# A change to a kernel

A Trainium2 kernel in raw Bass. Each change is traced through the code before it is run; then its result is given, and at the end why.

## The inputs

From the reference program:

~~~python
D_MODEL = 2048
BATCH = 1
SEQ = 128
DEPTH = 2
DEC_BATCH = 1
DEC_SEQ = 256
PAST_LEN = 128
GRID_W = 64
HEAD_DIM = 128
A_Q_HEADS = 8
A_KV_HEADS = 2
B_HEADS = 8
A_WIDTH = A_Q_HEADS * HEAD_DIM
A_KV_WIDTH = A_KV_HEADS * HEAD_DIM
B_WIDTH = B_HEADS * HEAD_DIM
L0_WIDTH = A_WIDTH + B_WIDTH
L0_IN = A_WIDTH + 2 * A_KV_WIDTH + 3 * B_WIDTH + L0_WIDTH
NA_WIN_H = 8
NA_WIN_W = 16
MLA_HEADS = 16
Q_LORA = 512
KV_LORA = 512
QK_NOPE = 128
QK_ROPE = 64
V_DIM = 128
L1_WIDTH = MLA_HEADS * V_DIM
L1_IN = Q_LORA + KV_LORA + QK_ROPE + L1_WIDTH
Q_BLOCK = 128
ROPE_THETA = 10000.0
EPS = 1e-6
NEG_INF = -1e30
kernel_name = 'hybrid_diffusion_prefix_step'
_drawn_inputs = setup_inputs
def setup_inputs(seed: int = 0) -> dict:
    key = jax.random.key(seed)
    ks = jax.random.split(key, 28)
    f32 = jnp.float32
    def nrm(k, shape, scale=1.0):
        return jax.random.normal(k, shape, f32) * scale
    def gain(k, n):
        return 1.0 + 0.05 * jax.random.normal(k, (n,), f32)
    D = D_MODEL
    return {
        'x_prompt': nrm(ks[0], (BATCH, SEQ, D)),
        'x_sample': nrm(ks[1], (DEC_BATCH, DEC_SEQ, D)),
        'cache_l0_a_k': nrm(ks[2], (DEC_BATCH, PAST_LEN, A_KV_HEADS, HEAD_DIM)),
        'cache_l0_a_v': nrm(ks[3], (DEC_BATCH, PAST_LEN, A_KV_HEADS, HEAD_DIM)),
        'cache_l0_b_k': nrm(ks[4], (DEC_BATCH, PAST_LEN, B_HEADS, HEAD_DIM)),
        'cache_l0_b_v': nrm(ks[5], (DEC_BATCH, PAST_LEN, B_HEADS, HEAD_DIM)),
        'cache_l1_ckv': nrm(ks[6], (DEC_BATCH, PAST_LEN, KV_LORA)),
        'cache_l1_krope': nrm(ks[7], (DEC_BATCH, PAST_LEN, QK_ROPE)),
        'c': nrm(ks[8], (DEC_BATCH, D)),
        'c_ctx': nrm(ks[9], (D,)),
        'l0_norm': gain(ks[10], D),
        'l0_ada_w': nrm(ks[11], (D, 3 * D), 0.5 * D ** -0.5),
        'l0_ada_b': nrm(ks[12], (3 * D,), 0.02),
        'l0_w_in': nrm(ks[13], (D, L0_IN), D ** -0.5),
        'l0_q_norm': gain(ks[14], HEAD_DIM),
        'l0_k_norm': gain(ks[15], HEAD_DIM),
        'l0_rpb': nrm(ks[16], (B_HEADS, 2 * NA_WIN_H - 1, 2 * NA_WIN_W - 1), 0.2),
        'l0_w_out': nrm(ks[17], (L0_WIDTH, D), L0_WIDTH ** -0.5),
        'l1_norm': gain(ks[18], D),
        'l1_ada_w': nrm(ks[19], (D, 3 * D), 0.5 * D ** -0.5),
        'l1_ada_b': nrm(ks[20], (3 * D,), 0.02),
        'l1_w_in': nrm(ks[21], (D, L1_IN), D ** -0.5),
        'l1_q_a_norm': gain(ks[22], Q_LORA),
        'l1_w_q_b': nrm(ks[23], (Q_LORA, MLA_HEADS * (QK_NOPE + QK_ROPE)), Q_LORA ** -0.5),
        'l1_kv_a_norm': gain(ks[24], KV_LORA),
        'l1_w_kv_b': nrm(ks[25], (KV_LORA, MLA_HEADS * (QK_NOPE + V_DIM)), KV_LORA ** -0.5),
        'l1_w_out': nrm(ks[26], (L1_WIDTH, D), L1_WIDTH ** -0.5),
        'final_norm': gain(ks[27], D),
    }
def setup_inputs(seed=0):
    import zlib
    import numpy as np
    out = dict(_drawn_inputs(seed))
    spreads = {}
    factors = {'cache_l0_a_k': 8.0,
     'cache_l0_a_v': 8.0,
     'cache_l0_b_k': 38.88,
     'cache_l0_b_v': 32.144,
     'cache_l1_ckv': 5.829,
     'cache_l1_krope': 8.0,
     'l0_q_norm': 8.0,
     'l0_rpb': 64.0,
     'l1_q_a_norm': 8.0,
     'l1_w_q_b': 2.676}
    for name, (base, spread) in spreads.items():
        noise = np.random.default_rng([zlib.crc32(name.encode()), seed]).standard_normal(out[name].shape)
        drawn = base * np.exp(spread * noise) if base else spread * noise
        out[name] = __import__('jax').numpy.asarray(drawn.astype(out[name].dtype))
    for name, factor in factors.items():
        out[name] = (out[name] * factor).astype(out[name].dtype)
    return out
~~~

## The kernel

This version passes the check below. Parts that the changes do not touch are left out, as marked.

~~~python
from contextlib import ExitStack
import numpy as np
import concourse.bass as bass
from concourse import mybir
F32 = mybir.dt.float32
F32R = mybir.dt.float32r
ALU = mybir.AluOpType
ACT = mybir.ActivationFunctionType
X = mybir.AxisListType.X
P = 128
D = 2048
KT = D // P
CH = 512
NT = 3
TOK = NT * P
KEYS = 4 * P
# ... lines 17 to 20 left out
ROPE = 64
BESIDE = P // 4
OWN = P + BESIDE
NEAR = P + OWN
SLOT = 1024
SPC = KT * CH // SLOT
KPS = SLOT // CH
RAW_RING, HI_RING, ADA_RING = 6, 3, 7
ADA_PAIRS = 5
V_RING, P_RING = 3, 4
SHARED = 2
V_GATE = KT - SHARED
SUMS = [(4, 0), (4, 1), (3, 0), (3, 1)]
SLICES = KT // KPS
HALVES = 2 * KT
EPS = 1e-6
# ... lines 37 to 42 stand in the diff
PAIR_UNITS = 2 * NT
N_A, N_B, N_OUT, N_GATE, N_H = 2, 2, D // CH, D // CH, 4
EARLY = 12
LAST = 3
Y_CUT = D // 2
W_KV = 0
W_QA = W_KV + SPC
W_A = W_QA + SPC
W_B = W_A + N_A * 2 * SPC
W_O0 = W_B + (N_B * 4 - 1) * SPC
W_QL = W_O0 + N_OUT * SPC
W_KR = W_QL + 2 * SPC
W_G = W_KR + 1
# ... lines 56 to 72 left out
T_A_PER = 1 + GROUP + UNITS
T_B_PER = 2 * GROUP + UNITS
# ... lines 75 to 107 left out
def need(eng, sem, count):
    if count > 0:
        eng.wait_ge(sem, count)
# ... lines 111 to 117 left out
        self.before = Pair(index - 1) if index > 0 else None
# ... lines 119 to 122 left out
        self.eng, self.sem, self.k = eng, sem, 0
# ... lines 124 to 130 left out
def build(nc, t_in, t_out):
    ctx = ExitStack()
    with ctx:
        top = [(nc.sbuf_base + 63) // 64 * 64]
        def sb(name, shape, dt=F32, at=None):
            size = int(np.prod(shape[1:])) * 4
            offset = top[0] if at is None else at
            if at is None:
                top[0] += (size + 31) // 32 * 32
            return nc.alloc_sbuf_tensor_at(name, [P] + list(shape[1:]), dt, offset=offset)
        def sem(name):
            return ctx.enter_context(nc.semaphore(name))
        hi_at = top[0]
        act_hi = sb("act_hi", [P, KT, TOK], F32R)
        act_h = sb("act_h", [P, KT, TOK], F32, at=hi_at)
        lo_at = top[0]
        act_lo = sb("act_lo", [P, KT, TOK], F32R)
        act_f = sb("act_f", [P, KT, TOK], F32, at=lo_at)
# ... lines 149 to 154 left out
        w_hi = sb("w_hi", [P, HI_RING, SLOT], F32R)
        ada_at = top[0]
        ada = sb("ada", [P, ADA_RING, SLOT])
        p_ring, v_ring = ada[:, 0:P_RING], ada[:, P_RING:P_RING + V_RING]
        gate_acc = sb("gate_acc", [P, 2, 2, SLOT], F32, at=ada_at)
        gate_ring = sb("gate_ring", [P, V_RING, SLOT], F32, at=ada_at + 4 * SLOT * 4)
        gate_bc = sb("gate_bc", [P, 2, D], F32, at=ada_at)
        fnorm = sb("fnorm", [P, D], F32, at=ada_at + 2 * D * 4)
        w_hi_ql = sb("w_hi_ql", [P, LAST, SLOT], F32R, at=ada_at + 2 * D * 4)
        ckv_hi = sb("ckv_hi", [P, 4, KEYS], F32R, at=ada_at)
        ckv_lo = sb("ckv_lo", [P, 4, KEYS], F32R, at=ada_at + 4 * KEYS * 4)
        qn_hi = sb("qn_hi", [P, 4, TOK], F32R, at=ada_at + 8 * KEYS * 4)
        qn_lo = sb("qn_lo", [P, 4, TOK], F32R, at=ada_at + 8 * KEYS * 4 + 4 * TOK * 4)
# ... lines 168 to 175 stand in the diff
        prob = sb("prob", [P, 3, 3 * P])
        probT = sb("probT", [P, 2, 3 * P])
        rows = sb("rows", [P, 6, CH])
        bias_at = top[0]
        bias_room = sb("bias_room", [P, 4, CH])
# ... lines 181 to 186 stand in the diff
        krT = sb("krT", [P, KEYS], at=bias_at + 2 * CH * 4)
        krows = sb("krows", [P, 4, 2, ROPE], at=bias_at + (2 * CH + KEYS) * 4)
        late_at = top[0]
        swapped = sb("swapped", [P, CH])
        kcache = swapped
        cos0 = sb("cos0", [P, 2, HEAD]); sin0 = sb("sin0", [P, 2, HEAD])
        cos1 = sb("cos1", [P, 2, ROPE]); sin1 = sb("sin1", [P, 2, ROPE])
        ident = sb("ident", [P, P])
        gain_q = sb("gain_q", [P, HEAD]); gain_k = sb("gain_k", [P, HEAD])
        vec = sb("vec", [P, 6 * KT])
        vecT = vec[:, 0:4 * KT].rearrange("p (a k) -> p a k", a=4)
        ada_bias = vec[:, 4 * KT:6 * KT]
        half_tanh = sb("half_tanh", [P, 2, KT])
# ... lines 200 to 207 left out
        bias_acc = sb("bias_acc", [P, 2, 2, CH], F32, at=bias_at)
# ... lines 209 to 212 left out
        spare_k = sb("spare_k", [P, 2, 2, CH], F32, at=kT_at)
        spare_q = sb("spare_q", [P, 2, CH], F32, at=qT_at)
# ... lines 215 to 217 left out
        ada_pair += [sb("ada_bias_room", [P, 2 * SLOT], at=bias_at)[:], sb("ada_key_room", [P, 2 * SLOT], at=kT_at)[:]]
# ... lines 219 to 225 left out
        AD = bank("ada_bank")
        S = [bank("scores0"), bank("scores1")]
        TB = bank("turned")
        OB = bank("attended")
        BX = [S[0], S[1], TB, OB]
# ... lines 231 to 234 left out
        hi_ready = sem("hi_ready")
        batch_hi = sem("batch_hi"); batch_low = sem("batch_low")
        lo_ready = sem("lo_ready")
        w_used = sem("w_used")
        ada_used = sem("ada_used")
        p_in = [sem(f"p_in{i}") for i in range(P_RING)]; p_used = sem("p_used"); spare_used = sem("spare_used")
        spare_in = sem("spare_in")
        v_in = [sem(f"v_in{i}") for i in range(V_RING)]; v_used = sem("v_used")
        gv_in = [sem(f"gv_in{i}") for i in range(V_RING)]; gv_used = sem("gv_used")
        column_set = sem("column_set"); summed = sem("summed")
        rows_free = sem("rows_free")
        slice_copied = sem("slice_copied")
        rows_zero = sem("rows_zero")
# ... lines 248 to 254 stand in the diff
        s_done = sem("s_done"); mx_ready = sem("mx_ready"); p_ready = sem("p_ready")
        pv_done = sem("pv_done"); o_done = sem("o_done")
        v_own = sem("v_own")
        ss_ready = sem("ss_ready"); ms_ready = sem("ms_ready"); rstd_ready = sem("rstd_ready")
        xn_ready = sem("xn_ready")
        gate_done = sem("gate_done")
        tanh_ready = sem("tanh_ready"); silu_ready = sem("silu_ready")
        x_in = [sem(f"x_in{i}") for i in range(NT)]
        const_in = sem("const_in"); late_in = sem("late_in"); vec_in = sem("vec_in"); ident_in = sem("ident_in"); rows_in = sem("rows_in")
        set_up = sem("set_up")
        kvn_ready = sem("kvn_ready"); qn_ready = sem("qn_ready"); group_copied = sem("group_copied")
        cache_in = sem("cache_in"); kc_in = sem("kc_in"); vc_in = sem("vc_in")
        bias_in = sem("bias_in"); bias_ready = sem("bias_ready")
# ... lines 268 to 327 left out
        def _(sp):
            def load_w(w):
                need(sp, w_used, w + 1 - RAW_RING)
                r = w % RAW_RING
                sp.dma_start(w_raw[:, r, :], t_in["w_all"][w])\
                    .then_inc(raw_in[r], 16)
            def load_ada(q):
                need(sp, ada_used, 2 * (q + 1 - ADA_PAIRS))
                sp.dma_start(ada_pair[q % ADA_PAIRS], t_in["ada_first"][q]).then_inc(ada_in[q % ADA_PAIRS], 16)
            sp.dma_start(vec[:], t_in["vectors"]).then_inc(vec_in, 16)
            sp.dma_start(u[:, 0, :], t_in["x_prompt"][0]).then_inc(x_in[0], 16)
            for t in range(2):
                sp.dma_start(u[:, 1 + t, :], t_in["x_sample"][0, t * P:(t + 1) * P, :])\
# ... lines 341 to 350 left out
            def load_visit(q):
                for i in range(VISIT):
                    p = VISIT * q + i
                    need(sp, p_used, p + 1 - P_RING)
                    sp.dma_start(p_ring[:, p % P_RING, :], t_in["ada_all"][p])\
                        .then_inc(p_in[p % P_RING], 16)
            def load_spare():
                for n, place in enumerate(spare):
                    sp.dma_start(place, t_in["ada_all"][3 * HALVES + n]
                                 .rearrange("p (g n) -> p g n", g=2)).then_inc(spare_in, 16)
            def load_sum(v):
# ... lines 362 to 364 left out
                sp.dma_start(v_ring[:, v % V_RING, :], t_in["ada_all"][at]).then_inc(v_in[v % V_RING], 16)
            def load_gate_sum(v):
                need(sp, gv_used, v + 1 - V_RING)
                at = 3 * HALVES + 2 * (KT - V_GATE + v % V_GATE) + v // V_GATE
                sp.dma_start(gate_ring[:, v % V_RING, :], t_in["ada_all"][at]).then_inc(gv_in[v % V_RING], 16)
# ... lines 370 to 402 left out
        def _(pe):
# ... lines 404 to 415 left out
            def chunk_slot(w, j, m, made=None, banks=G, depth=NT, tiles=range(NT)):
# ... lines 417 to 420 left out
                for t in tiles:
# ... lines 422 to 424 left out
                    rows_t = slice(t * P, (t + 1) * P)
# ... lines 426 to 436 left out
            def slot_tile(w, j, t):
                need(pe, lo_ready, w + 1)
                rows_t = slice(t * P, (t + 1) * P)
# ... lines 440 to 549 left out
            def gather_slice(e):
                need(pe, slice_copied, e + 1)
                need(pe, t_free, T_M + e)
                turn(TB, [rows[:, e % 2, b * P:(b + 1) * P] for b in range(4)]).then_inc(t_done, 1)
# ... lines 554 to 566 left out
            def turn_in(tau, parts):
                need(pe, t_free, tau)
                turn(TB, parts).then_inc(t_done, 1)
            def token_blocks(rows_, col):
                return [rows_[:, t, col:col + P] for t in range(NT)]
            def out_tile(x, w, m, piece):
                j = piece // NT
                chunk_slot(w + j, j, m, (x_free, x), tiles=[piece % NT])
            def finish_turned_chunk(x, w, m, first, o_all, t_all):
                chunk_slot(w + first, first, m, (x_free, x))
                pe.wait_ge(o_done, o_all)
                pe.wait_ge(t_free, t_all)
                for k in range(EARLY, KT):
                    turn_out(x + k, token_blocks(u, k * P))
                for j in range(first + 1, SPC):
                    chunk_slot(w + j, j, m, (x_free, x))
# ... lines 583 to 592 stand in the diff
                if t == 0:
                    last = pe.matmul(s[:, 0:P], query, kT[:, h, 0:P], start=True, stop=True)
                elif t == 1:
                    last = pe.matmul(s[:, 0:NEAR], query, kT[:, h, P:P + NEAR], start=True, stop=True)
                else:
                    pe.matmul(s[:, 0:P], query, kT[:, h, P:2 * P], start=True, stop=True)
                    last = pe.matmul(s[:, P:NEAR], query, kT[:, h, 3 * P:3 * P + OWN], start=True, stop=True)
                last.then_inc(s_done, 1)
            def prob_turn(n, t, tau):
                need(pe, p_ready, n + 1)
                blocks = [prob[:, n % 3, b * P:(b + 1) * P] for b in range(1 if t == 0 else 3)]
                turn_in(tau, blocks)
            def attend(n, t, tau, values, latent=(1, 2, 3)):
                need(pe, t_free, tau + 1)
# ... lines 607 to 648 left out
            for i in range(N_A):
                m, tau, n0 = (M_A + i * (2 * NT)), (T_A + i * T_A_PER), (N_UA + i * UNITS)
                for j in range(SPC):
                    if j == SPC - 1:
                        need(pe, t_free, tau + 2)
# ... lines 654 to 668 left out
                def attend_a(n):
                    attend(n0 + n, n % NT, tau + (1 + GROUP + n), lambda kt: v_group[:, kt, :])
                for n in range(UNITS):
                    prob_turn(n0 + n, n % NT, tau + (1 + GROUP + n))
                    if n + 2 < UNITS:
                        if (n + 2) % NT == 0:
                            need(pe, t_free, tau + 2 + (n + 2) // NT)
# ... lines 676 to 684 left out
            for i in range(N_B):
                w0, m = W_B + i * 4 * SPC, (M_B + i * 4 * NT)
                tau, n0 = (T_B + i * T_B_PER), (N_UB + i * UNITS)
                for j in range(3 * SPC):
                    if j == 3 * SPC - 1:
                        need(pe, t_free, tau + 2 * GROUP)
# ... lines 691 to 702 left out
                    if SPC + 1 <= j < SPC + 5:
# ... lines 704 to 707 left out
                        turn_in(tau + (GROUP + h), [b[0], kcache[:, h * P:(h + 1) * P], b[1], b[2]])
                    if i == N_B - 1 and early_u0(j):
                        pe.wait_ge(o_done, n0)
                        pe.wait_ge(t_free, tau + 2 * GROUP)
# ... lines 712 to 714 left out
                def attend_b(n):
                    h = n // NT
                    attend(n0 + n, n % NT, tau + (2 * GROUP + n),
                           lambda kt: v4[:, kt, h * P:(h + 1) * P], (1, 2, 3) if n % NT == 1 else (1, 3, 2))
                for n in range(UNITS):
                    prob_turn(n0 + n, n % NT, tau + (2 * GROUP + n))
# ... lines 721 to 748 left out
            for k in range(KT):
                low = (AD[0:ROPE, 0:TOK], kr_pair[:, k, 0], act_lo[:, k, :])
                if k > 0:
                    pe.matmul(*low, start=False, stop=False)
                last = pe.matmul(AD[:, 0:TOK], kr_pair[:, k].rearrange("p s n -> p (s n)"), act_hi[:, k, :],
                                 start=(k == 0), stop=(k == KT - 1))
                if k == 0:
                    pe.matmul(*low, start=False, stop=False)
# ... lines 757 to 779 left out
            def rope_chunk(c):
# ... lines 781 to 783 left out
                for j in range(R_SLOTS):
# ... lines 785 to 787 left out
                    for t in range(NT):
                        if j == 0:
                            pe.wait_ge(evac, m + t + 1 - 4)
                        rows_t = slice(t * P, (t + 1) * P)
# ... lines 792 to 807 left out
            def pair_product(g, c):
# ... lines 809 to 820 left out
                cols = slice((c % 2) * P, (c % 2 + 1) * P)
                if c < 2:
                    last = product(bank_[:, 0:TOK], [((hi_[:, k, cols], lo_[:, k, cols]),
                                                      (qn_hi[:, k], qn_lo[:, k])) for k in range(4)])
                elif c < 4:
                    last = product(bank_[:], [((hi_[:, k, cols], lo_[:, k, cols]),
                                               (ckv_hi[:, k], ckv_lo[:, k])) for k in range(4)])
                else:
                    for n in range(2):
                        kt = 2 * (c - 4) + n
                        rows_t = slice(kt * P, (kt + 1) * P)
# ... lines 832 to 835 left out
            def score_pair(g, t):
# ... lines 837 to 840 left out
                rows_t = slice(t * P, (t + 1) * P)
                keys = slice(0, P) if t == 0 else slice(P, KEYS)
                width = P if t == 0 else 3 * P
                for h in range(2):
                    pe.matmul(S[h][:, 0:width], qT[:, 2 * g.parity + h, rows_t],
                              kT[:, 2 * g.parity + h, keys], start=True, stop=False)
                for h in range(2):
                    half = slice(ROPE * h, ROPE * (h + 1))
                    last = pe.matmul(S[h][:, 0:width], rope_rows(g.index)[half, rows_t], krT[half, keys],
                                     start=False, stop=True, tile_position=(ROPE * h, 0))
                last.then_inc(s_done, 2)
# ... lines 852 to 911 left out
        def _(act):
            copy = lambda out, in_, scale=1.0: act.activation(out, in_, ACT.Copy, scale=scale)
            def split_hi(w, width=SLOT):
                landed(act, raw_in, w)
                need(act, w_used, hi_free(w))
                if w == W_KR:
                    copy(kr_pair[:, :, 0], w_raw[:, w % RAW_RING, :].rearrange("p (k n) -> p k n", k=KT))\
                        .then_inc(hi_ready, 1)
                    return
                copy(hi_slot(w)[:, 0:width], w_raw[:, w % RAW_RING, 0:width])\
                    .then_inc(hi_ready, 1)
            def act_high(k):
                act.wait_ge(h_ready, k + 1)
                copy(act_hi[:, k, :], act_f[:, k, :]).then_inc(hhi, 1)
            def batch_high(b):
                t, q = BATCHES[b]
                rows_t, v = slice(t * P, (t + 1) * P), min(t, 1)
# ... lines 929 to 937 left out
                quad = slice(QUAD * q, QUAD * (q + 1))
                copy(act_hi[:, quad, rows_t], act_f[:, quad, rows_t]).then_inc(batch_hi, 1)
            def turned_high(x, out, width):
                need(act, x_done, x + 1)
                copy(out, bank_of(x)[:, 0:width]).then_inc(xhi, 1)
# ... lines 943 to 947 left out
            def evacuate(m, w, outs, scale=1.0, banks=G):
                for t, out in enumerate(outs):
                    tile_done(m, w, t)
                    copy(out, banks[t][:], scale).then_inc(evac, 1)
            def evacuate_gate(m, w, col, tiles=range(NT), banks=G):
                for t in tiles:
                    tile_done(m, w, t)
                    copy(u[:, t, col:col + CH], banks[t][:], 0.5)
                    act.activation(stage[1][:, t, :], banks[t][:], ACT.Tanh, scale=0.5).then_inc(evac, 1)
            def exponent(n, t, full=3 * P):
                width = P if t == 0 else full
                need(act, mx_ready, n + 1)
                need(act, pv_done, n - 2)
                need(act, o_done, n - 3)
                act.activation(prob[:, n % 3, 0:width], S[n % 2][:, 0:width], ACT.Exp,
                               bias=nmax[:, n % 4:n % 4 + 1],
                               accum_out=rsum[:, n % 4:n % 4 + 1]).then_inc(p_ready, 1)
# ... lines 965 to 970 stand in the diff
                copy_turned(tau, probT[:, n % 2, 0:width], width)
            def square_sums(rows_, sizes, at, width, before):
                for t, tile in enumerate(sizes):
                    if before + t > 0:
                        act.wait_ge(ss_ready, before + t)
                    act.activation(stage_flat[:, 0:width], rows_[:, tile, 0:width], ACT.Square,
                                   accum_out=ss[:, at + t:at + t + 1]).then_inc(ss_ready, 1)
            act.dma_start(ident[:], t_in["ident"]).then_inc(ident_in, 16)
            act.wait_ge(vec_in, 16)
            act.activation(half_tanh[:], vecT[:, 0:2, :], ACT.Tanh, scale=0.5).then_inc(tanh_ready, 1)
            for t in range(NT):
                act.wait_ge(x_in[t], 16)
                square_sums(u, [t], t, D, t)
            act.wait_ge(rstd_ready, 1)
            copy(u[:, 1, :], u[:, 1, :], rstd[:, 1:2]).then_inc(xn_ready, 1)
            def copy_slice(e):
                act.wait_ge(ada_used, SPC * (e + 1))
                need(act, t_done, T_M + e - 1)
                copy(rows[:, e % 2, :], AD[:]).then_inc(slice_copied, 1)
            def token_copies(tiles):
                for k in tiles:
                    act.wait_ge(x0_done, k + 1)
                    copy(act_f[:, k, :], QB[k % len(QB)][:, 0:TOK]).then_inc(x0_free[1], 1)
# ... lines 994 to 1019 left out
            for i in range(N_A):
                m, tau, n0 = (M_A + i * (2 * NT)), (T_A + i * T_A_PER), (N_UA + i * UNITS)
                for j in range(SPC):
                    w = (W_A + j + i * (2 * SPC))
                    if j == 0:
                        need(act, evac, m)
                        need(act, o_done, n0)
                        act.wait_ge(ms_ready, 2)
                        for t in range(NT):
                            act.activation(stage[1][:, t, :], stage[0][:, t, :], ACT.Square)\
                                .then_inc(ss_ready, 1)
                    if j == 1:
                        act.wait_ge(kvn_ready, 1)
                        act.wait_ge(cache_in, 32)
                        need(act, t_done, tau)
                        need(act, pv_done, n0)
                        copy(k_group, v4[:, :, slice(i * HEAD, i * HEAD + HEAD)]).then_inc(group_copied, 1)
# ... lines 1037 to 1052 stand in the diff
                        evacuate_gate(m, (W_A + SPC - 1 + i * (2 * SPC)), i * CH, [0, 1])
                    prob_copy(n0 + n, n % NT, tau + (1 + GROUP + n))
                    if n + 2 < UNITS:
                        exponent(n0 + (n + 2), (n + 2) % NT)
                    if n == 0:
                        evacuate_gate(m, (W_A + SPC - 1 + i * (2 * SPC)), i * CH, [2])
                    for j in beside(n):
                        w = (W_A + SPC + j + i * (2 * SPC))
                        if j == SPC - 1:
                            evacuate(m + NT, w, [stage[0][:, t, :] for t in range(NT)])
                        split_hi(w + 2)
            for i in range(N_B):
                m, tau = (M_B + i * 4 * NT), (T_B + i * T_B_PER)
                n0 = (N_UB + i * UNITS)
                for j in range(3 * SPC):
# ... lines 1068 to 1077 left out
                    if 2 <= j < 6:
                        copy_turned(tau + (j - 2), qT[:, j - 2, :], TOK)
                    if SPC + 2 <= j < SPC + 6:
                        h = j - SPC - 2
                        need(act, t_done, tau + GROUP + h + 1)
                        copy(kT[:, h, KEYS:KEYS + BESIDE], TB[:, 2 * P:2 * P + BESIDE], SC0)
                        copy_turned(tau + (GROUP + h), kT[:, h, 0:KEYS], KEYS, SC0)
                    split_hi(w + 2)
                    if i == N_B - 1:
                        for k in early_u0(j):
                            turned_high(X_U0 + k, act_hi[:, k, :], TOK)
                act.wait_ge(kb_out, 16 * (i + 1))
                need(act, t_done, tau + 2 * GROUP)
# ... lines 1091 to 1093 left out
                for n in range(UNITS):
                    if n == 0:
                        evacuate_gate(m + (2 * NT), w_gate, i * CH + N_A * CH, [0, 1])
                    prob_copy(n0 + n, n % NT, tau + (2 * GROUP + n))
# ... lines 1098 to 1108 left out
            def chunk_squares(i, res, sums, tiles=range(NT)):
                cols = slice(i * CH, i * CH + CH)
                for t in tiles:
                    need(act, res_done, res + t + 1)
                    need(act, ss_ready, sums + t)
                    act.activation(prob[:, 0:2, :].rearrange("p a n -> p (a n)")[:, 0:CH], u[:, t, cols],
                                   ACT.Square, accum_out=ss[:, slice(i * NT + t, i * NT + t + 1)])\
                        .then_inc(ss_ready, 1)
            def out_product(x, w, m, res, sums, chunks, first):
                split_hi(w + first + 2)
                for k in range(EARLY, KT):
                    turned_high((x + k), act_hi[:, k, :], TOK)
# ... lines 1121 to 1172 left out
            copy(krot, AD[:, 0:TOK]).then_inc(evac, 1)
# ... lines 1174 to 1179 left out
            for i in range(N_GATE):
                for j in range(SPC if i < N_GATE - 1 else SPC - 1):
                    if i == N_GATE - 1:
                        if j == 0:
                            act.wait_ge(rows_free, ROWS_0 + 5)
                        if j < 4:
                            turned_high(X_QN + j, qn_hi[:, j, :], TOK)
                        else:
                            turned_high(X_CKV + j - 4, ckv_hi[:, j - 4, :], KEYS)
# ... lines 1189 to 1191 left out
                if i == N_GATE - 1:
                    split_hi(last_w + 2)
                    evacuate_gate(M_G + i * NT, last_w, col, [0], gate_banks(i))
                    turned_high(X_CKV + 3, ckv_hi[:, 3, :], KEYS)
# ... lines 1196 to 1205 left out
            def rope_copy(index):
                act.wait_ge(x_done, X_R + index + 1)
                copy(rope_rows(index), bank_of(X_R + index)[:, 0:TOK]).then_inc(x_free, 1)
            def pair_out(g, c):
# ... lines 1210 to 1216 left out
                if c < 2:
                    copy(qT[:, h + c, :], bank_[:, 0:TOK], SC1).then_inc(evac, 1)
                elif c < 4:
                    copy(kT[:, h + c - 2, 0:KEYS], bank_[:]).then_inc(evac, 1)
                else:
                    copy(v4[:, 2 * (c - 4):2 * (c - 3), h * P:(h + 2) * P],
# ... lines 1223 to 1225 left out
            def pair_attention(g, following):
                for t in range(NT):
                    n = 2 * t
                    for k in early_u1(g, n):
                        turned_high(X_U1 + k, act_hi[:, k, :], TOK)
# ... lines 1231 to 1254 left out
            def scale_left(t):
# ... lines 1256 to 1258 left out
                copy(part, part, rstd[:, t:t + 1]).then_inc(y_left, 1)
# ... lines 1260 to 1270 left out
        def _(dve):
            own = Chain(dve, v_own)
            def split_lo(w, width=SLOT):
                need(dve, hi_ready, w + 1)
                r = w % RAW_RING
                if w == W_KR:
                    dve.tensor_tensor(kr_pair[:, :, 1], w_raw[:, r, :].rearrange("p (k n) -> p k n", k=KT),
                                      kr_pair[:, :, 0].bitcast(F32), ALU.subtract).then_inc(lo_ready, 1)
                    return
                dve.tensor_tensor(w_lo[:, r, 0:width], w_raw[:, r, 0:width],
                                  hi_slot(w)[:, 0:width].bitcast(F32), ALU.subtract).then_inc(lo_ready, 1)
            def modulate(k):
                for v, cols in ((0, slice(0, P)), (1, slice(P, TOK))):
                    last = dve.tensor_scalar(act_f[:, k, cols], act_f[:, k, cols], mod[:, 1, v, k:k + 1],
                                             mod[:, 0, v, k:k + 1], ALU.mult, ALU.add)
                last.then_inc(h_ready, 1)
            def act_low(k):
                dve.wait_ge(hhi, k + 1)
                dve.tensor_tensor(act_lo[:, k, :], act_f[:, k, :], act_hi[:, k, :].bitcast(F32),
                                  ALU.subtract).then_inc(hlo, 1)
            def batch_modulate(b):
                t, q = BATCHES[b]
                rows_t, v = slice(t * P, (t + 1) * P), min(t, 1)
# ... lines 1294 to 1300 left out
            def batch_lower(b):
                t, q = BATCHES[b]
                at = (slice(None), slice(QUAD * q, QUAD * (q + 1)), slice(t * P, (t + 1) * P))
                dve.wait_ge(batch_hi, b + 1)
                dve.tensor_tensor(act_lo[at], act_f[at], act_hi[at].bitcast(F32), ALU.subtract)\
                    .then_inc(batch_low, 1)
            def token_copies(tiles):
                for k in tiles:
                    dve.wait_ge(x0_done, k + 1)
                    dve.tensor_copy(act_f[:, k, :], QB[k % len(QB)][:, 0:TOK]).then_inc(x0_free[0], 1)
# ... lines 1311 to 1329 left out
            def modulation_slice(e):
                need(dve, t_done, T_M + e + 1)
                at = slice(KPS * e, KPS * (e + 1))
                out = mod[:, :, :, at]
                blocks = TB[:].rearrange("p (b g r) -> p b r g", b=4, g=4)[:, :, 0:2]
                dve.reduce_sum(gathered[:].rearrange("p (b v) -> p b v", b=4), blocks, X).then_inc(t_free, 1)
                need(dve, t_free, T_M + e + 1)
# ... lines 1337 to 1342 left out
            def add_rows(third_at, used, count):
                dve.wait_ge(used, count)
# ... lines 1345 to 1347 left out
            def add_sums(third_at, part, bank_, count):
                dve.wait_ge(summed, count)
                rows_at = rows[part, third_at, :]
                dve.tensor_tensor(rows_at, bank_[part, :], rows_at, ALU.add).then_inc(rows_free, 1)
            def add_third(n):
                add_sums(SUMS[2 * n][0], slice(None), AD, n + 1)
# ... lines 1354 to 1359 left out
            def part_product(at, v):
# ... lines 1361 to 1365 left out
                if v == 0:
                    landed(dve, v_in, at)
                    need(dve, v_used, at)
                    if at == V_MOVED[2]:
                        need(dve, t_done, T_B + T_B_PER + 2 * GROUP)
# ... lines 1371 to 1434 left out
                    own.sync()
                else:
                    last.then_inc(done, 1)
            def maximum(n, t, h=0, biased=False):
                width = P if t == 0 else NEAR if biased else 3 * P
                s = S[n % 2]
                need(dve, s_done, n + 1)
                need(dve, p_ready, n - 3)
                if biased and t > 0:
                    own.add(dve.tensor_tensor(s[:, P:NEAR], s[:, P:NEAR], bias[:, h, t - 1, :], ALU.add))
                    own.sync()
                dve.tensor_reduce(nmax[:, n % 4:n % 4 + 1], s[:, 0:width], X, ALU.max,
                                  negate=True).then_inc(mx_ready, 1)
# ... lines 1448 to 1453 stand in the diff
                copy_turned(tau, probT[:, n % 2, 0:width], width)
            def output(n, t, col):
                need(dve, p_ready, n + 1)
                own.add(dve.reciprocal(rinv[:, n % 4:n % 4 + 1], rsum[:, n % 4:n % 4 + 1]))
                own.sync()
                need(dve, pv_done, n + 1)
                at = u[:, t, col:col + P]
                dve.scalar_tensor_tensor(out=at, in0=OB[:, n % 4 * P:(n % 4 + 1) * P],
                                         scalar=rinv[:, n % 4:n % 4 + 1], in1=at,
                                         op0=ALU.mult, op1=ALU.mult).then_inc(o_done, 1)
            def finish_gate(m, gates, col, tiles=range(NT)):
                for t in tiles:
                    need(dve, evac, m + t + 1)
# ... lines 1467 to 1470 left out
            def turned_low(x, hi, out, width, high_at):
                dve.wait_ge(xhi, high_at + 1)
                dve.tensor_tensor(out, bank_of(x)[:, 0:width], hi.bitcast(F32), ALU.subtract)\
                    .then_inc(x_free, 1)
            def low_block(x, xh, k):
                turned_low(x + k, act_hi[:, k, :], act_lo[:, k, :], TOK, xh + k)
# ... lines 1477 to 1511 left out
            for first, counts in ((N_UA, (s_done, mx_ready, p_ready, pv_done, o_done)),
                                  (T_M, (t_done, t_free)), (RES_0, (res_done,)),
                                  (ROWS_0, (rows_free,))):
                for count in counts:
                    dve.memset(begun[:, columns:columns + 1], 0.0).then_inc(count, first)
# ... lines 1517 to 1558 left out
            for i in range(N_A):
                m, tau, n0 = (M_A + i * (2 * NT)), (T_A + i * T_A_PER), (N_UA + i * UNITS)
                for j in range(SPC):
                    if 1 <= j < 4:
                        split_lo(W_A + j + 2 + i * (2 * SPC))
                    x = [stage[0][:, t, :].rearrange("p (h d) -> p h d", h=GROUP) for t in range(NT)]
                    r = [spread(rstd[:, t * GROUP:(t + 1) * GROUP], [[1, GROUP], [0, HEAD]]) for t in range(NT)]
                    gains = spread(gain_q[:], [[0, GROUP], [1, HEAD]])
                    if j == 1:
                        need(dve, ss_ready, (3 * NT + i * NT))
                        own.add(dve.reduce_sum(ss[:, 0:NT * GROUP],
                                               stage[1].rearrange("p t (h d) -> p (t h) d", h=GROUP), X))
                        mean_squares(NT * GROUP, 1.0 / HEAD)
                        for t in range(2):
                            own.add(dve.tensor_tensor(x[t], x[t], gains, ALU.mult))
                        own.sync()
                        swap_halves(x[1], GROUP, HEAD, sin0[:, 0, :])
                        dve.wait_ge(rstd_ready, 2 + i + 1)
                        dve.tensor_tensor(x[0], x[0], r[0], ALU.mult).then_inc(qn_ready, 1)
                    if j == 2:
                        turn_halves(x[1], GROUP, HEAD, cos0[:, 0, :])
                        dve.tensor_tensor(x[1], x[1], r[1], ALU.mult).then_inc(qn_ready, 1)
                    if j == 3:
                        own.add(dve.tensor_tensor(x[2], x[2], gains, ALU.mult))
# ... lines 1583 to 1593 stand in the diff
                for n in range(UNITS):
                    if n + 2 < UNITS:
                        maximum(n0 + (n + 2), (n + 2) % NT)
                    if 1 <= n <= NT:
                        finish_gate(m, (0 + i * NT), i * CH, [n - 1])
                    if n > 0:
                        output(n0 + (n - 1), (n - 1) % NT, i * CH + (n - 1) // NT * P)
                    for j in beside(n):
                        split_lo(W_A + SPC + j + 2 + i * (2 * SPC))
                    part_product(i * SPC + 2 + n // 2, n % 2)
                output(n0 + (UNITS - 1), NT - 1, i * CH + (GROUP - 1) * P)
                if i == 0:
                    add_rows(2, p_used, P_END)
            for i in range(N_B):
# ... lines 1608 to 1640 left out
                output(n0 + (UNITS - 1), NT - 1, col + (GROUP - 1) * P)
# ... lines 1642 to 1666 left out
            def normalise_token(t, cols, stored):
                dve.wait_ge(rstd_ready, POW_X1 + t + 1)
                dve.wait_ge(*stored)
                dve.tensor_scalar(u[:, t, cols], u[:, t, cols], rstd[:, t:t + 1], None, ALU.mult)\
                    .then_inc(xn_ready, 1)
            first, rest = slice(0, D - CH), slice(D - CH, D)
# ... lines 1673 to 1729 left out
            dve.wait_ge(late_in, 3 * 16)
            place = BX[X_KROW % 4]
            sides = place[:, 0:TOK].rearrange("p (t s d) -> p t s d", t=NT, s=2)
# ... lines 1733 to 1740 left out
            for t in range(2):
                rotate(krows[:, 2 + t, 0:1, :], 1, ROPE, cos1[:, t, :], sin1[:, t, :])
# ... lines 1743 to 1746 left out
            for i in range(N_GATE - 1):
                for j in range(3 if i == 0 else 0, SPC):
                    split_lo(W_G + j + 2 + i * SPC)
                    gate_products(W_G + j + i * SPC)
                    if i == N_GATE - 2 and j == 7:
                        add_sums(5, slice(None), S[0], 3)
                finish_gate((M_G + i * NT), ((N_A + N_B) * NT + i * NT), i * CH)
            done = N_GATE - 1
            for j in range(SPC):
                if j < 4:
                    turned_low(X_QN + j, qn_hi[:, j, :], qn_lo[:, j, :], TOK, XH_QN + j)
                else:
                    turned_low(X_CKV + j - 4, ckv_hi[:, j - 4, :], ckv_lo[:, j - 4, :], KEYS, XH_CKV + j - 4)
# ... lines 1760 to 1763 left out
            for c in range(2):
                split_lo(W_R + c * R_SLOTS + 2)
                for t in range(1, NT):
                    dve.wait_ge(evac, M_R + c * NT + t + 1)
                    need(dve, rope_ready, 2 * c + t - 1)
                    rotate(stage[c][:, t, :].rearrange("p (h d) -> p h d", h=8), 8, ROPE,
                           cos1[:, t - 1, :], sin1[:, t - 1, :], rope_ready)
# ... lines 1771 to 1806 left out
            def gain_chunk(i):
                cols = slice(i * CH, i * CH + CH)
                dve.wait_ge(ss_ready, SS_LAT + (i + 1) * NT)
                for t in range(NT):
                    dve.tensor_tensor(u[:, t, cols], u[:, t, cols], fnorm[:, cols], ALU.mult)\
# ... lines 1812 to 1864 left out
        def _(pool):
            def power(at, width):
                need(pool, ms_ready, at + 1)
                part = slice(0, width)
                pool.tensor_tensor(rstd[:, part], ms[:, part], mhalf[:, part], ALU.pow).then_inc(rstd_ready, 1)
            def token_power(at, t):
                need(pool, ms_ready, at + t + 1)
                one = slice(t, t + 1)
# ... lines 1873 to 1882 left out
            for name, tile in (("l0_q_norm", gain_q), ("l0_k_norm", gain_k)):
                to_all(tile[:], t_in[name], const_in)
            for sliced, name, tile in ((3, "cos0", cos0), (4, "sin0", sin0)):
                pool.wait_ge(h_ready, sliced * KPS)
                pool.dma_start(tile[:], t_in[name]).then_inc(const_in, 16)
            for a, (sliced, name) in enumerate(((5, "cache_l0_a_k"), (6, "cache_l0_a_v"))):
                pool.wait_ge(h_ready, sliced * KPS)
                pool.dma_start(cached[:, a], t_in[name][0].rearrange("t h d -> t (h d)")).then_inc(cache_in, 16)
            power(1, 2 * NT)
            pool.wait_ge(kvn_ready, 1)
            pool.dma_start(t_out["a_k"][0].rearrange("t h d -> t (h d)"), v4[:, 0, 0:2 * HEAD])\
                .then_inc(side_out, 16)
            pool.dma_start(t_out["a_v"][0].rearrange("t h d -> t (h d)"), v4[:, 0, 2 * HEAD:4 * HEAD])\
                .then_inc(side_out, 16)
            power(2, NT * GROUP)
            pool.wait_ge(rows_zero, 1)
            b0, b1 = t_in["l0_ada_b"], t_in["l1_ada_b"]
            for g in range(4):
                group = slice(32 * g, 32 * g + 2)
                pool.dma_start(rows[group, 2, :], bass.AP(b0.tensor, b0.offset + 2 * D + g * CH,
# ... lines 1903 to 1912 stand in the diff
            vb = t_out["b_v"][0].rearrange("t h d -> t (h d)")
            pool.wait_ge(side_out, 32)
# ... lines 1915 to 1920 stand in the diff
                pool.dma_start(v4[:, 1, :], vc[:, slice(i * CH, i * CH + CH)]).then_inc(vc_in, 16)
                pool.dma_start(bias[:].rearrange("p h q n -> p (h q n)"), t_in["bias_all"][i])\
                    .then_inc(bias_in, 16)
                pool.wait_ge(bias_in, 16 * (i + 1))
                flat = bias[:].rearrange("p h q n -> p h (q n)")
                pool.tensor_tensor(flat, flat, spread(mask[:], [[0, GROUP], [1, 2 * OWN]]), ALU.add)\
                    .then_inc(bias_ready, 1)
                need(pool, evac, m + NT)
                pool.dma_start(kb[:, slice(i * CH, i * CH + CH)], stage[1][:, 0, :]).then_inc(kb_out, 16)
                need(pool, evac, m + 2 * NT)
                pool.dma_start(vb[:, slice(i * CH, i * CH + CH)], v4[:, 0, :]).then_inc(vb_out, 16)
            def gate_rows(layer, third, after):
                pool.wait_ge(rows_free, ROWS_0 + 1 + 4 * layer)
# ... lines 1934 to 1941 left out
            for i in range(N_OUT):
                need(pool, res_done, (RES_0 + i * NT))
                cols = slice(i * CH, i * CH + CH)
                pool.dma_start(stage[1][:, 0, :], t_in["x_prompt"][0][:, cols]).then_inc(res_in, 16)
                pool.dma_start(stage[1][:, 1:3, :],
                               t_in["x_sample"][0].rearrange("(t p) n -> p t n", p=P)[:, :, cols])\
                    .then_inc(res_in, 16)
                if i < N_OUT - 1:
                    need(pool, res_done, (RES_0 + NT + i * NT))
                    pool.dma_start(x1_dram[:, :, cols], u[:, :, cols]).then_inc(x1_out, 16)
            for t in range(NT):
                token_power(POW_X1, t)
                pool.dma_start(x1_dram[:, t, cols], u[:, t, cols]).then_inc(x1_last[t], 16)
            pool.wait_ge(spare_used, 1)
            for name, tile in (("l1_q_a_norm", gain_ql), ("l1_kv_a_norm", gain_kv)):
                to_all(tile[:], t_in[name], gain_in)
            pool.wait_ge(vb_out, N_B * 16)
            pool.dma_start(v4[:, 1, :], t_in["cache_l1_ckv"][0]).then_inc(lc_in, 16)
            pool.dma_start(krows[:, 1, 0, :], t_in["cache_l1_krope"][0]).then_inc(lc_in, 16)
# ... lines 1961 to 1965 left out
            to_all(fnorm[:], t_in["final_norm"], fn_in)
            for i in range(N_OUT):
                need(pool, res_done, (RES_0 + (N_OUT + i) * NT))
                pool.dma_start(stage[1], x1_dram[:, :, slice(i * CH, i * CH + CH)]).then_inc(res_in, 16)
# ... lines 1970 to 1990 left out
def lay_out(x):
# ... lines 1992 to 2031 left out
    for n, width in ((0, HEAD), (1, ROPE)):
# ... lines 2033 to 2041 left out
    keys = np.stack([token[0:OWN], np.concatenate([token[P:2 * P], token[0:BESIDE]])])[:, None]
    col, key = query % GRID_W, keys % GRID_W
    start = np.clip(col - WIN // 2, 0, GRID_W - WIN)
    arrays["mask"] = np.ascontiguousarray(
        np.where((key >= start) & (key < start + WIN), 0.0, -1e30).astype(np.float32).transpose(1, 0, 2))
    dy = keys // GRID_W - query // GRID_W + 2 * 4 - 1
    dx = np.clip(key - col + WIN - 1, 0, 2 * WIN - 2)
    arrays["bias_all"] = np.ascontiguousarray(
        f["l0_rpb"][:, dy, dx].reshape(N_B, GROUP, 2, P, OWN).transpose(0, 3, 1, 2, 4)
        .reshape(N_B, P, GROUP * 2 * OWN))
# ... lines 2052 to 2059 left out
def kernel(**inputs):
# ... lines 2061 to 2064 left out
    t_in = {n: nc.dram_tensor(f"in_{n}", a.shape, F32, kind="ExternalInput").ap()
            for n, a in arrays.items()}
    t_out = {n: nc.dram_tensor(f"out_{n}", s, F32, kind="ExternalOutput").ap() for n, s in OUTS}
    build(nc, t_in, t_out)
# ... lines 2069 to 2072 left out
~~~

## The check

Each version is built for the chip and then run in the instruction-level simulator with its race detector on. The run must end, and the outputs must be finite and agree with the reference within bounds. A version can fail by a data race, a semaphore race, a deadlock, NaN or inf, wrong values, a read of memory that it has not written, or a refusal by the build. The simulator fills memory that was never written with NaN and refuses most reads of bytes that still belong to an earlier tile.

## Change 1, to the kernel above

~~~diff
--- before.py
+++ after.py
@@ -37,6 +37,7 @@
 SC0 = HEAD ** -0.5
 SC1 = (HEAD + ROPE) ** -0.5
 GROUP = 4
+LATENT = TOK - P
 UNITS = GROUP * NT
 PAIR_SLOTS = 3
 PAIR_PRODUCTS = 6
@@ -168,8 +169,10 @@
         st = sb("st", [P, 2, NT, CH])
         qT_at = top[0]
         qT = sb("qT", [P, GROUP, TOK])
+        q_hi = sb("q_hi", [P, GROUP, TOK], F32R, at=qT_at)
         kT_at = top[0]
         kT = sb("kT", [P, GROUP, KEYS + BESIDE])
+        k_hi = sb("k_hi", [P, GROUP, KEYS + BESIDE], F32R, at=kT_at)
         k_group = kT[:, 1, 0:KEYS].rearrange("p (t d) -> p t d", t=4)
         v_group = kT[:, 2, 0:KEYS].rearrange("p (t d) -> p t d", t=4)
         v4 = sb("v4", [P, 4, CH])
@@ -181,6 +184,8 @@
         bias = sb("bias", [P, GROUP, 2, OWN], at=bias_at)
         mask = sb("mask", [P, 2, OWN], at=bias_at + 2 * GROUP * OWN * 4)
         assert 2 * (GROUP + 1) * OWN <= 4 * CH
+        qa_lo = sb("qa_lo", [P, GROUP, LATENT], F32R, at=bias_at)
+        ka_lo = sb("ka_lo", [P, KEYS - P], F32R, at=bias_at + GROUP * LATENT * 4)
         gain_ql = sb("gain_ql", [P, CH], at=bias_at)
         gain_kv = sb("gain_kv", [P, CH], at=bias_at + CH * 4)
         krot = qT[:, 0, :]
@@ -248,7 +253,7 @@
         x0_done = sem("x0_done"); x0_free = [sem("x0_free_even"), sem("x0_free_odd")]
         mm_done = sem("mm_done")
         evac = sem("evac")
-        t_done = sem("t_done"); t_free = sem("t_free")
+        t_done = sem("t_done"); t_free = sem("t_free"); turned_hi = sem("turned_hi")
         x_done = sem("x_done"); x_free = sem("x_free")
         xhi = sem("xhi")
         h_ready = sem("h_ready"); hhi = sem("hhi"); hlo = sem("hlo")
@@ -583,10 +588,14 @@
             def score(n, h, t, kh):
                 need(pe, p_ready, n - 1)
                 s = S[n % 2]
-                keys = slice(0, P) if t == 0 else slice(P, KEYS)
-                width = P if t == 0 else 3 * P
-                pe.matmul(s[:, 0:width], qT[:, h, t * P:(t + 1) * P], kT[:, kh, keys],
-                          start=True, stop=True).then_inc(s_done, 1)
+                if t == 0:
+                    last = pe.matmul(s[:, 0:P], qT[:, h, 0:P], kT[:, kh, 0:P], start=True, stop=True)
+                else:
+                    high, low = q_hi[:, h, t * P:(t + 1) * P], qa_lo[:, h, (t - 1) * P:t * P]
+                    pe.matmul(s[:, 0:3 * P], low, k_hi[:, kh, P:KEYS], start=True, stop=False)
+                    pe.matmul(s[:, 0:3 * P], high, ka_lo[:], start=False, stop=False)
+                    last = pe.matmul(s[:, 0:3 * P], high, k_hi[:, kh, P:KEYS], start=False, stop=True)
+                last.then_inc(s_done, 1)
             def near_score(n, h, t):
                 need(pe, p_ready, n - 1)
                 s, query = S[n % 2], qT[:, h, t * P:(t + 1) * P]
@@ -965,6 +974,10 @@
             def copy_turned(tau, out, cols, scale=1.0):
                 need(act, t_done, tau + 1)
                 copy(out, TB[:, 0:cols], scale).then_inc(t_free, 1)
+            def turned_halves(tau, whole, high, cols):
+                need(act, t_done, tau + 1)
+                copy(whole, TB[:, 0:P])
+                copy(high, TB[:, P:cols]).then_inc(turned_hi, 1)
             def prob_copy(n, t, tau):
                 need(act, pv_done, n - 1)
                 width = P if t == 0 else 3 * P
@@ -1037,16 +1050,16 @@
                         copy(v_group, v4[:, :, slice(i * HEAD + 2 * HEAD, i * HEAD + 2 * HEAD + HEAD)])\
                             .then_inc(group_copied, 1)
                     if j == 3:
-                        copy_turned(tau, kT[:, 0, 0:KEYS], KEYS)
+                        turned_halves(tau, kT[:, 0, 0:P], k_hi[:, 0, P:KEYS], KEYS)
                     if j >= 6:
-                        copy_turned(tau + (j - 5), qT[:, j - 6, :], TOK)
+                        turned_halves(tau + (j - 5), qT[:, j - 6, 0:P], q_hi[:, j - 6, P:TOK], TOK)
                     if j == SPC - 1:
                         exponent(n0, 0)
                         exponent(n0 + 1, 1)
                     split_hi(w + 2)
                     if j == SPC - 1:
                         for h in (2, 3):
-                            copy_turned(tau + 1 + h, qT[:, h, :], TOK)
+                            turned_halves(tau + 1 + h, qT[:, h, 0:P], q_hi[:, h, P:TOK], TOK)
                 need(act, qn_ready, (NT + i * NT))
                 for n in range(UNITS):
                     if n == 0:
@@ -1448,6 +1461,11 @@
             def copy_turned(tau, out, cols):
                 need(dve, t_done, tau + 1)
                 dve.tensor_copy(out, TB[:, 0:cols]).then_inc(t_free, 1)
+            def turned_lower(count, high, low, cols):
+                dve.wait_ge(turned_hi, count)
+                dve.tensor_tensor(low, TB[:, P:cols], high.bitcast(F32), ALU.subtract).then_inc(t_free, 1)
+            def query_lower(i, h):
+                turned_lower(i * (1 + GROUP) + 2 + h, q_hi[:, h, P:TOK], qa_lo[:, h, :], TOK)
             def prob_copy(n, t, tau):
                 need(dve, pv_done, n - 1)
                 width = P if t == 0 else 3 * P
@@ -1583,11 +1601,18 @@
                         own.sync()
                         rotate(x[2], GROUP, HEAD, cos0[:, 1, :], sin0[:, 1, :])
                         dve.tensor_tensor(x[2], x[2], r[2], ALU.mult).then_inc(qn_ready, 1)
+                    if j == 4:
+                        turned_lower(i * (1 + GROUP) + 1, k_hi[:, 0, P:KEYS], ka_lo[:], KEYS)
+                    if j >= 6:
+                        query_lower(i, j - 6)
                     if j == SPC - 1:
                         maximum(n0, 0)
                         maximum(n0 + 1, 1)
                     if not 1 <= j < 4:
                         split_lo(W_A + j + 2 + i * (2 * SPC))
+                    if j == SPC - 1:
+                        for h in (2, 3):
+                            query_lower(i, h)
                     if j in sums_in_a:
                         for v in range(2):
                             part_product(i * SPC + sums_in_a[j], v)
@@ -1903,10 +1928,9 @@
                                                           [[0, 2], [1, CH]])).then_inc(rows_in, 16)
                 pool.dma_start(rows[group, 3:6, :], bass.AP(b1.tensor, b1.offset + g * CH,
                                                             [[0, 2], [D, 3], [1, CH]])).then_inc(rows_in, 16)
-            for name, tile in (("mask", mask), ("cos1", cos1), ("sin1", sin1)):
+            for name, tile in (("cos1", cos1), ("sin1", sin1)):
                 pool.dma_start(tile[:], t_in[name]).then_inc(late_in, 16)
             power(3, NT * GROUP)
-            pool.wait_ge(late_in, 3 * 16)
             kc = t_in["cache_l0_b_k"][0].rearrange("t h d -> t (h d)")
             vc = t_in["cache_l0_b_v"][0].rearrange("t h d -> t (h d)")
             kb = t_out["b_k"][0].rearrange("t h d -> t (h d)")
@@ -1915,6 +1939,9 @@
             for i in range(N_B):
                 m, n0 = (M_B + i * 4 * NT), (N_UB + i * UNITS)
                 need(pool, o_done, n0)
+                if i == 0:
+                    pool.dma_start(mask[:], t_in["mask"]).then_inc(late_in, 16)
+                    pool.wait_ge(late_in, 3 * 16)
                 if i > 0:
                     pool.wait_ge(vb_out, 16 * i)
                 pool.dma_start(kcache[:], kc[:, slice(i * CH, i * CH + CH)]).then_inc(kc_in, 16)
~~~

### Trace

1. The hunks, in order.
 - Constant `LATENT = TOK - P` = 256.
 - `q_hi` over `qT_at` and `k_hi` over `kT_at`, both F32R aliases.
 - `qa_lo` at `bias_at` and `ka_lo` at `bias_at + 4096`.
 - New semaphore `turned_hi`.
 - `score`: t=0 keeps one fp32 matmul; t=1,2 use three F32R matmuls into `S[n % 2]`.
 - ACT `turned_halves` replaces five `copy_turned` calls per A group, reading bank TB.
 - DVE `turned_lower` and `query_lower` read TB, write the low parts and increment `t_free`.
 - DVE calls at j=4, j=6, j=7, and two more after the j=7 `split_lo`.
 - Pool: the `mask` load and the `late_in` wait move into the B loop at i=0.

2. Extents. `qa_lo` is 4·256·4 = 4096 bytes, offsets 0 to 4096. `ka_lo` is 384·4 = 1536 bytes, 4096 to 5632. `bias_room` is 4·512·4 = 8192 bytes, so both fit, with no growth. `bias` covers 0 to 5120 and `mask` 5120 to 6400. Does `ka_lo` meet `mask`? Yes, in 5120 to 5632, so the order of the mask load matters.

3. Mask order. The mask DMA now follows `need(pool, o_done, n0)` with n0 = N_UB. The last A unit's `output` waits `pv_done` for that unit before its `o_done` increment, and PE issues `attend` after the score of the same unit. The Trainium skill's TensorE page says matmuls start and complete in program order, so all `ka_lo` and `qa_lo` reads have ended. The bias DMA into 0 to 5120 sits behind the same wait. Pool then waits `late_in` 3·16 before its `tensor_tensor` on `mask`. Three DMAs give exactly 48, so 48 means all landed, as does DVE's later wait. The removed wait guarded nothing else printed between its old and new positions. Closed.

4. Other tenants of the bias room during A. `bias_acc` covers all 8192 bytes. Its uses are not printed. In the passing version the mask was loaded after `power(2, ...)`, which follows the mean squares made by DVE at j=1 of the first A group, and it stayed through B; a live whole-room accumulator would have been overwritten. The new writes begin at j=4 of that group, after that point on DVE. `ada_bias_room` belongs to the opening `ada_first` stage. `gain_ql`, `krT` and `krows` are loaded after B. Unprinted partial use of `bias_acc` cannot be ruled on; nothing printed puts it here.

5. Counts of `turned_hi`. ACT increments for the key (j=3), q0 (j=6), q1 (j=7), q2, q3: five per group. DVE waits i·5+1 for the key and i·5+2+h for queries: 1, 2, 3, 4, 5 for i=0 and 6 to 10 for i=1. One increment belongs to each wait, in the same order. `t_free` still rises once per turn, from DVE.

6. Does DVE's increment cover ACT's first copy into `kT[:, 0, 0:P]`, which has none of its own? The second copy is later on ACT and carries the increment; the Trainium skill's PSUM page calls the ScalarE queue strict FIFO. PE's reads after `t_free` therefore follow both copies.

7. Bank TB. ACT reads, then increments `turned_hi`; DVE reads after that wait; PE's next turn waits `t_free`. For the turn at tau+1, PE needs t_free = tau+1, which comes from the key's `turned_lower`. No two engines hold TB at once. ACT's next read waits for `t_done`, which follows that turn.

8. Deadlock question at j=3/4. ACT waits for the key's turn before `split_hi` of slot 5. DVE finished low slot 5 at j=3 only after high slot 5, then waits `turned_hi` at j=4 before low slot 6. ACT has already passed the key copy to produce high 5, so DVE's wait is met. At j=6, ACT copies q0 before high slot 8; DVE waits for it before low slot 8, which needs high 8 anyway. No tighter demand is made.

9. j=7. DVE runs `query_lower(i, 1)`, then maximum n0 and n0+1. ACT copies q1 before `exponent`, which needs those maxima. Could PE place q1's turn behind something needing a maximum? Scores n0 and n0+1 need `p_ready` n0-1 and n0, both already met, and ACT already stood before its exponents on this turn. PE needs t_free tau+2 for the first score: key plus q0, supplied by DVE at j=4 and j=6. No cycle.

10. Then ACT does `split_hi`, q2, q3; DVE does `split_lo`, lower q2, lower q3. The q3 turn needs t_free tau+4, which is q2's lowering, and q2 needs only ACT's copy. DVE has no unmet work placed before it that ACT needs: the two maxima precede. The low slot 9 matches high slot 9. The PE lines 654 to 668 are left out, but ACT was already held there on q3's turn. `part_product` at a j in `sums_in_a` now comes after any lowering at that j; whether PE needs it earlier is unprinted.

11. Score readiness. n=1 (h=0,t=1) reads q0 under tau+2. In the loop, n+2=3 (h=1) needs tau+3, n+2=6 needs tau+4, n+2=9 needs tau+5: each is exactly the lowering of that head. `k_hi[:, kh, P:KEYS]` is written only for index 0. The old key copy also wrote only `kT[:, 0]`, so the A calls must pass kh=0.

12. Reuse in group i=1. ACT waits `o_done` n0 at j=0 before rewriting query and key storage. DVE rewrites `ka_lo` at j=4 after its own last `output`, which waited `pv_done`. DVE's reads of `q_hi` and `k_hi` precede `t_free`, then a PE turn, then `t_done`, then any ACT rewrite, including B's first copies.

13. Operands and values. `tensor_tensor` takes one PSUM and one SBUF input, legal, output F32R in SBUF. Low is TB minus the rounded high, the form used for `act_lo`. The three products lo·hi, hi·lo, hi·hi omit only lo·lo. The slice `qa_lo[:, h, (t-1)*P:t*P]` is columns 0 to 128 for t=1 and 128 to 256 for t=2, matching tokens 128 and 256. Key columns P:KEYS match the 384 of `ka_lo`. `start=True` occurs on the first matmul, covering all 384 columns of one bank; the others accumulate. `s_done` is on the last.

14. Weighing. The riskiest new access is `ka_lo` against the relocated mask load; it closes by `need(pool, o_done, n0)` ahead of the DMA. The wait order around j=7 also closes from the printed lines. What remains is unprinted use of the bias room and PE's placement of turns. The forecast is that the version passes.

Verdict before the run: it passes the check (chance of passing: 83 in 100).

### Result

The version passed the check. It also gave the right result on a Trainium2 chip.

## Why change 1 passed

A near version failed with a data race:

~~~text
RaceCondition: Single-core race (core 0)
WRITE(ka_lo_81) without proper synchronization with prior op WRITE(mask_79) that updates late_in to 16, but this WRITE only waited on late_in >= 0. The prior op is SDMA packets on SWDGE queue 0 (qPoolDynamic) engines 0,1,2,3,4,5,6,7,8,9,10,11,12,13,14,15 (#16 on engine 0).
Prior Instruction I-12850 :  PL DMACopy out=[dt.float32@mask_79_set:[[320, 128], [1, 320]]] in=[dt.float32@in_mask_set:[[320, 128], [1, 320]]] queue=qPoolDynamic mode=Copy oob_is_err=True cce_op=AluOpType.bypass single_packet=False ant_dge_precooked=False  update:S[late_in]+=16
[cut]
~~~

From that version to this one:

~~~diff
--- before.py
+++ after.py
@@ -1929,8 +1929,7 @@
                 pool.dma_start(rows[group, 3:6, :], bass.AP(b1.tensor, b1.offset + g * CH,
                                                             [[0, 2], [D, 3], [1, CH]])).then_inc(rows_in, 16)
-            for name, tile in (("mask", mask), ("cos1", cos1), ("sin1", sin1)):
+            for name, tile in (("cos1", cos1), ("sin1", sin1)):
                 pool.dma_start(tile[:], t_in[name]).then_inc(late_in, 16)
             power(3, NT * GROUP)
-            pool.wait_ge(late_in, 3 * 16)
             kc = t_in["cache_l0_b_k"][0].rearrange("t h d -> t (h d)")
             vc = t_in["cache_l0_b_v"][0].rearrange("t h d -> t (h d)")
@@ -1941,4 +1940,7 @@
                 m, n0 = (M_B + i * 4 * NT), (N_UB + i * UNITS)
                 need(pool, o_done, n0)
+                if i == 0:
+                    pool.dma_start(mask[:], t_in["mask"]).then_inc(late_in, 16)
+                    pool.wait_ge(late_in, 3 * 16)
                 if i > 0:
                     pool.wait_ge(vb_out, 16 * i)
~~~

The easiest break is the shared bias room. `mask` sits at `bias_at + 2 * GROUP * OWN * 4`, bytes 5120 to 6400. The new `ka_lo` sits at `bias_at + GROUP * LATENT * 4`, bytes 4096 to 5632. They share 5120 to 5632, and `ka_lo` is written and read in both A groups.

In this version the mask load follows `need(pool, o_done, n0)` at i=0, so every A unit has been output. Each `output` waited on `pv_done`, which PE raises after that unit's score. The Trainium skill's TensorE page says matmuls complete in program order, so the reads of `ka_lo` have ended. DVE's writes of it precede those reads. `pool.wait_ge(late_in, 3 * 16)` counts all three loads, so the mask has landed before the Pool add reads it.

The near version loaded `mask` before `power(3, NT * GROUP)`, while the A groups were running. Its message names `WRITE(ka_lo_81)` against `WRITE(mask_79)`, with `late_in >= 0` waited. The message does not print the later instruction; it is likely `turned_lower(i * (1 + GROUP) + 1, k_hi[:, 0, P:KEYS], ka_lo[:], KEYS)`. The rule comes from the code and the message: two tenants of the same bytes need a wait or an explicit drain between a compute engine's last use of one and the other's DMA write.

The trace in hindsight. The forecast was right. Steps 2 and 3 decided it: the overlap of 5120 to 5632 and the wait `need(pool, o_done, n0)` before the relocated load. The near version's message confirms that this was the real danger. Step 4 on `bias_acc`, step 9 on where PE places the turn of q1, step 10 on the lines of PE and `sums_in_a`, and step 11 on `kh` being 0 all rested partly on left-out lines. The pass settles these for this build: no race, deadlock or wrong value came from them. The trace named no second fault. The chip result is given separately as right, and does not rest on the simulator's pass.

To carry over. When a new buffer is laid over bytes that a later phase fills by DMA, compute both byte ranges and find the wait that holds that DMA until the new buffer's last read. A count on the DMA's own semaphore orders only those that wait for it, directly or through a later increment of an engine that waited.
